# A change to a kernel

A Trainium2 kernel in raw Bass for eight cores. Each change is traced through the code before it is run; then its result is given, and at the end why.

## The inputs

From the reference program:

~~~python
D_MODEL = 1024
BATCH = 8
SEQ = 2048
DEPTH = 1
ATTN_WIDTH = 512
HEAD_DIM = 64
N_DIFF_HEADS = ATTN_WIDTH // (2 * HEAD_DIM)
CONV_WIDTH = 512
CONV_KERNEL = 31
N_BUCKETS = 32
MAX_DISTANCE = 128
Q_BLOCK = 128
LN_EPS = 1e-5
DEEPNORM_ALPHA = (2.0 * DEPTH) ** 0.25
DEEPNORM_BETA = (8.0 * DEPTH) ** -0.25
D_IN = 4 * ATTN_WIDTH + 3 * CONV_WIDTH + 2 * D_MODEL
SPLITS = (ATTN_WIDTH, 2 * ATTN_WIDTH, 3 * ATTN_WIDTH, 4 * ATTN_WIDTH,
          4 * ATTN_WIDTH + 2 * CONV_WIDTH, 4 * ATTN_WIDTH + 3 * CONV_WIDTH)
kernel_name = "hybrid_diffattn_conformer_gated_deepnorm"
def setup_inputs(seed: int = 0) -> dict:
    key = jax.random.key(seed)
    ks = jax.random.split(key, 16)
    f32 = jnp.float32
    x = jax.random.normal(ks[0], (BATCH, SEQ, D_MODEL), f32)
    w_in = jax.random.normal(ks[1], (DEPTH, D_MODEL, D_IN), f32) * D_MODEL ** -0.5
    col_scale = jnp.ones((D_IN,), f32).at[2 * ATTN_WIDTH:3 * ATTN_WIDTH].set(DEEPNORM_BETA)
    w_in = w_in * col_scale
    lambda_qk = jax.random.normal(ks[2], (DEPTH, 4, HEAD_DIM), f32) * 0.1
    subln_w = 1.0 + 0.02 * jax.random.normal(ks[3], (DEPTH, 2 * HEAD_DIM), f32)
    w_attn_proj = jax.random.normal(ks[4], (DEPTH, ATTN_WIDTH, D_MODEL), f32) * ATTN_WIDTH ** -0.5 * DEEPNORM_BETA
    conv_w = jax.random.normal(ks[5], (DEPTH, CONV_KERNEL, CONV_WIDTH), f32) * CONV_KERNEL ** -0.5
    conv_b = 0.02 * jax.random.normal(ks[6], (DEPTH, CONV_WIDTH), f32)
    conv_ln_g = 1.0 + 0.02 * jax.random.normal(ks[7], (DEPTH, CONV_WIDTH), f32)
    conv_ln_b = 0.02 * jax.random.normal(ks[8], (DEPTH, CONV_WIDTH), f32)
    w_conv_proj = jax.random.normal(ks[9], (DEPTH, CONV_WIDTH, D_MODEL), f32) * CONV_WIDTH ** -0.5 * DEEPNORM_BETA
    b_conv_proj = 0.02 * jax.random.normal(ks[10], (DEPTH, D_MODEL), f32)
    w_out = jax.random.normal(ks[11], (DEPTH, D_MODEL, D_MODEL), f32) * D_MODEL ** -0.5 * DEEPNORM_BETA
    post_ln_g = 1.0 + 0.02 * jax.random.normal(ks[12], (DEPTH, D_MODEL), f32)
    post_ln_b = 0.02 * jax.random.normal(ks[13], (DEPTH, D_MODEL), f32)
    rel_bias = 0.5 * jax.random.normal(ks[14], (N_BUCKETS, N_DIFF_HEADS), f32)
    return {"x": x, "w_in": w_in, "lambda_qk": lambda_qk, "subln_w": subln_w,
            "w_attn_proj": w_attn_proj, "conv_w": conv_w, "conv_b": conv_b,
            "conv_ln_g": conv_ln_g, "conv_ln_b": conv_ln_b, "w_conv_proj": w_conv_proj,
            "b_conv_proj": b_conv_proj, "w_out": w_out, "post_ln_g": post_ln_g,
            "post_ln_b": post_ln_b, "rel_bias": rel_bias}
~~~

## The kernel

This version passes the check below. Parts that the changes do not touch are left out, as marked.

~~~python
import math
from contextlib import ExitStack
import numpy as np
import concourse.bass as bass
import concourse.mybir as mybir
from concourse.ap import AP
from concourse.bass_utils import run_bass_kernel_spmd
F32 = mybir.dt.float32
BF16 = mybir.dt.bfloat16
AF = mybir.ActivationFunctionType
ALU = mybir.AluOpType
N_CORES = 8
# ... lines 13 to 16 left out
LN_EPS = 1e-5
# ... lines 18 to 21 left out
class _Op:
    __slots__ = ("eng", "fn", "deps", "dma", "signal", "sem_key", "sig_val", "prev_ring")
# ... lines 24 to 26 left out
        self.dma = dma
# ... lines 28 to 32 left out
class Sched:
# ... lines 34 to 42 left out
    def add(self, eng, fn, reads=(), writes=(), banks=(), dma=False, after=()):
        op = _Op(eng, fn, dma)
        deps = []
        for k in after:
            lw = self.last_write.get(k)
            if lw is not None:
                deps.append(lw)
            deps.extend(self.readers.get(k, ()))
        for r in reads:
            lw = self.last_write.get(r)
            if lw is not None:
                deps.append(lw)
        for w in writes:
            lw = self.last_write.get(w)
            if lw is not None:
                deps.append(lw)
            deps.extend(self.readers.get(w, ()))
        for b in banks:
            lt = self.bank_last.get(b)
            if lt is not None and lt.eng != eng:
                deps.append(lt)
        if eng != "pe":
            deps.extend(self.phase_deps)
        seen = set()
        for p in deps:
            if id(p) in seen or p is op:
                continue
            seen.add(id(p))
            if (not p.dma) and p.eng == eng and eng == "pe":
                continue
            p.signal = True
            op.deps.append(p)
        for r in reads:
            self.readers.setdefault(r, []).append(op)
        for w in writes:
            self.last_write[w] = op
            self.readers[w] = []
        for b in banks:
            self.bank_last[b] = op
        self.q[eng].append(op)
        return op
# ... lines 84 to 127 left out
    def emit(self):
        nc = self.nc
        with ExitStack() as es:
# ... lines 131 to 153 left out
            def run(ename):
                def body(eng):
                    waited = {}
                    for op in self.q[ename]:
# ... lines 158 to 169 left out
                        ins = op.fn(eng)
                        if op.dma:
                            ins.then_inc(sems[op.sem_key], 16)
                        elif op.signal:
                            ins.then_inc(sems[op.sem_key], 1)
# ... lines 175 to 189 left out
class Arena:
# ... lines 191 to 195 left out
    def alloc(self, name, shape, dtype):
        esz = 2 if dtype == BF16 else 4
        size = esz
        for s in shape[1:]:
            size *= s
        size = (size + 31) // 32 * 32
        assert self.p + size <= self.end, (name, self.p, size, self.end)
        self.n += 1
        t = self.nc.alloc_sbuf_tensor_at("%s_%d" % (name, self.n), list(shape), dtype, offset=self.p)
        self.p += size
        return t
    def alloc_at(self, name, shape, dtype, offset):
        self.n += 1
        return self.nc.alloc_sbuf_tensor_at("%s_%d" % (name, self.n), list(shape), dtype, offset=offset)
# ... lines 210 to 232 left out
def host_prep(inputs, T, D):
    KC = D // 128
# ... lines 235 to 265 left out
def build(T=SEQ, D=D_MODEL):
    KC = D // 128
    NTB = T // 128
    NTT = T // 512
# ... lines 270 to 272 left out
    dt_in = lambda name, shape: nc.dram_tensor(name, list(shape), F32, kind="ExternalInput").ap()
# ... lines 274 to 276 left out
    wv_d = dt_in("w_v", [128, KC, 512])
    wab_d = dt_in("w_ab", [4, 128, KC, 256])
    wgc_d = dt_in("w_gc", [128, KC, 512])
# ... lines 280 to 296 left out
    S = Sched(nc)
    A = Arena(nc, 16512, 229344)
    pdd = [nc.alloc_psum_tensor("pd%d" % i, [128, 1024], F32) for i in range(4)]
    ps = [pdd[k // 2][:, (k % 2) * 512:(k % 2) * 512 + 512] for k in range(8)]
    pd = [pdd[2], pdd[3]]
    psb = [p.bitcast(BF16) for p in ps]
    def B(i):
        return ("ps", i)
    xT = A.alloc("xT", [128, KC, T], BF16)
    oaT = A.alloc("oaT", [128, 4, T], BF16)
    upad = A.alloc("upad", [128, 4, T + 32], BF16)
    ucT = upad
    ident = A.alloc("ident", [128, 128], BF16)
# ... lines 310 to 317 left out
    convb = A.alloc("convb", [128, 4], F32)
    clng = A.alloc("clng", [128, 4], F32)
    clnb = A.alloc("clnb", [128, 4], F32)
    hg = A.alloc("hg", [128, 4], F32)
    hb = A.alloc("hb", [128, 4], F32)
    qg = A.alloc("qg", [128, 4], F32)
    qb = A.alloc("qb", [128, 4], F32)
    bcp = A.alloc("bcp", [128, KC], F32)
    wh_off = A.p
    wh = [A.alloc("wh", [128, KC, 384], BF16) for _ in range(2)]
    wv_off = A.p
    wv = A.alloc("wv", [128, KC, 512], BF16)
    wab_off = A.p
    wab = [A.alloc("wab", [128, KC, 256], BF16) for _ in range(2)]
    w4_off = A.p
    w4 = A.alloc("w4", [128, 16, NQ, 32], BF16)
    late_off = A.p
    UW = 540
    NU4 = 2
    u4 = [A.alloc("u4", [128, 4, UW], BF16) for _ in range(NU4)]
    qT = [A.alloc("qT", [128, T], BF16) for _ in range(2)]
# ... lines 339 to 345 stand in the diff
    var_sb = A.alloc("var_sb", [128, 512], F32)
    rstd_c = A.alloc("rstd_c", [128, 512], F32)
    NTH = 3
    th = [A.alloc("th", [128, 512], F32) for _ in range(NTH)]
    NPT = 4
    pT2 = [A.alloc("pT", [128, 2, 512], BF16) for _ in range(NPT)]
    BT8 = A.alloc("BT8", [128, 4, 2, 128], BF16)
# ... lines 353 to 362 left out
    NSGA = 4
    sga = [A.alloc("sga", [128, 512], F32) for _ in range(NSGA)]
    end_att = A.p
    A.p = ycf_off
# ... lines 367 to 374 left out
    A.p = end_att
    table_keys = ["lamt", "lamp0", "lamp1", "relb", "relb1", "ohs"] + [("lhsg", h) for h in range(4)] + \
                 [("btf", i) for i in range(2)] + [("grep", i) for i in range(2)] + [("gfar", i) for i in range(2)]
    def load_wh(h, k=None):
        s = h % 2
        if k is None:
            S.add("pool", lambda e: e.dma_start(out=wh[s][:, :, :], in_=wh_d[h]), writes=[("wh", s)] + [("whc", s, kk) for kk in range(4)], dma=True)
        else:
            S.add("pool", lambda e: e.dma_start(out=wh[s][:, 2 * k:2 * k + 2, :], in_=wh_d[h][:, 2 * k:2 * k + 2, :]),
                  writes=[("whc", s, k)], dma=True)
    def wh_keys(h):
        return [("wh", h % 2)] + [("whc", h % 2, k) for k in range(4)]
    def load_wab(m):
        S.add("pool", lambda e: e.dma_start(out=wab[m % 2][:, :, :], in_=wab_d[m]), writes=[("wab", m % 2)], dma=True)
    def load_xT(t, k=None):
        if k is None:
            S.add("pool", lambda e: e.dma_start(out=xT[:, :, t * 512:(t + 1) * 512], in_=xt_d[t]), writes=[("xT", t)], dma=True)
        else:
            S.add("pool", lambda e: e.dma_start(out=xT[:, 2 * k:2 * k + 2, t * 512:(t + 1) * 512], in_=xt_d[t][:, 2 * k:2 * k + 2, :]),
                  writes=[("xTc", k)], dma=True)
    def xT_keys(t):
        return [("xT", t)] + ([("xTc", k) for k in range(4)] if t == 0 else [])
    S.add("dve", lambda e: e.memset(identf[:, :], 1.0), writes=["identf"])
# ... lines 398 to 412 stand in the diff
             (convw, convw_d, "convw"), (convb, convb_d, "convb"), (clng, clng_d, "clng"), (clnb, clnb_d, "clnb"),
             (bcp, bcp_d, "bcp")]
    for tt, src, key in small:
        if len(tt.shape) == 3:
            S.add("sp", (lambda tt=tt, src=src: lambda e: e.dma_start(out=tt[:, :, :], in_=src[:, :, :]))(), writes=[key], dma=True)
        else:
            S.add("sp", (lambda tt=tt, src=src: lambda e: e.dma_start(out=tt[:, :], in_=src))(), writes=[key], dma=True)
    S.add("dve", lambda e: e.tensor_copy(ident[:, :], identf[:, :]), reads=["identf"], writes=["ident"])
# ... lines 421 to 428 left out
    for i in range(NU4):
# ... lines 430 to 434 left out
    S.add("dve", lambda e: e.tensor_scalar(out=subw8[:, :], in0=subw8[:, :], scalar1=0.5 * (1.0 - LAMBDA_INIT), scalar2=None,
                                           op0=ALU.mult), reads=["subw8"], writes=["subw8"])
    S.add("dve", lambda e: e.tensor_tensor(out=lamp[:, 0:64], in0=lamt[:, 0:64], in1=lamt[:, 64:128], op=ALU.mult),
          reads=["lamt"], writes=["lamp0"])
    S.add("dve", lambda e: e.tensor_tensor(out=lamp[:, 64:128], in0=lamt[:, 128:192], in1=lamt[:, 192:256], op=ALU.mult),
# ... lines 440 to 444 left out
    S.add("act", lambda e: e.activation(out=lams[:, 2:4], in_=lams[:, 0:2], func=AF.Exp), reads=["lams0", "lams1"],
          writes=["lams2"])
    S.add("dve", lambda e: e.scalar_tensor_tensor(out=neglam[:, :], in0=lams[:, 3:4], scalar=-LAMBDA_INIT, in1=lams[:, 2:3],
                                                  op0=ALU.add, op1=ALU.subtract), reads=["lams2"], writes=["neglam"])
    def late_tables():
        S.add("dve", lambda e: e.tensor_scalar(out=convw[:, :, :], in0=convw[:, :, :], scalar1=0.5, scalar2=None, op0=ALU.mult),
              reads=["convw"], writes=["convw"])
        S.add("dve", lambda e: e.tensor_tensor(out=w4[:, :, :, :].rearrange("p g q c -> p (g q) c"),
                                               in0=eye32[:, :].unsqueeze(1).to_broadcast([128, 16 * NQ, 32]),
                                               in1=convw[:, :, :].rearrange("p g q -> p (g q)").unsqueeze(2).to_broadcast([128, 16 * NQ, 32]),
                                               op=ALU.mult),
              reads=[("eye32", q) for q in range(4)] + ["convw"], writes=["w4"])
# ... lines 457 to 462 stand in the diff
        return "act" if evac_rr[0] % 2 == 0 else "dve"
    def copy_on(eng, out, in_):
        if eng == "act":
            return lambda e: e.copy(out=out, in_=in_)
        return lambda e: e.tensor_copy(out, in_)
    def mm_fm(w, c0, t, bank, keys):
        def mm(e):
            ins = None
            for c in range(KC):
                ins = e.matmul(ps[bank][:, :], w[:, c, c0:c0 + 128], xT[:, c, t * 512:(t + 1) * 512],
                               start=(c == 0), stop=(c == KC - 1))
            return ins
        S.add("pe", mm, reads=keys + xT_keys(t), banks=[B(bank)])
    def sink_qk(buf, key, h, t, bank, eng):
        S.add(eng, copy_on(eng, buf[h % 2][:, t * 512:(t + 1) * 512], ps[bank][:, :]), writes=[(key, h % 2, t)], banks=[B(bank)])
    def qk_unit(which, h, t, bank, eng):
        mm_fm(wh[h % 2], 0 if which == "qT" else 128, t, bank, wh_keys(h))
        sink_qk(qT if which == "qT" else kT, which, h, t, bank, eng)
    pcount = [0]
    def rot_bank():
        pcount[0] += 1
        return 4 + (pcount[0] - 1) % 4
    def v_unit(n):
        bank = rot_bank()
        def mm(e):
            ins = None
# ... lines 489 to 495 stand in the diff
    bt8_pending = []
    def flush_bt8():
        while bt8_pending:
            bt8_pending.pop(0)()
    def g_step(h):
        gb = 2 + h % 2
        flush_bt8()
        S.add("pe", lambda e: e.matmul(ps[gb][:, 0:384], lhsg[h][:, :], ohs[:, :], start=True, stop=True),
              reads=[("lhsg", h), "ohs"], banks=[B(gb)])
        S.add("dve", lambda e: e.tensor_copy(grep[h % 2][:, 383:384], ps[gb][:, 382:383]), writes=[("gfar", h % 2)], banks=[B(gb)])
        S.add("dve", lambda e: e.tensor_scalar(out=grep[h % 2][:, 0:383], in0=ps[gb][:, 0:383], scalar1=grep[h % 2][:, 383:384], scalar2=None,
                                               op0=ALU.subtract), reads=[("gfar", h % 2)], writes=[("grep", h % 2)], banks=[B(gb)])
        S.add("sp", lambda e: e.dma_start(out=gscr.ap()[h * 128:(h + 1) * 128, :], in_=grep[h % 2][:, :]),
              reads=[("grep", h % 2), ("gfar", h % 2)], writes=[("gscr", h)], dma=True)
        for dist in range(2):
            src = AP(gscr, h * 128 * 384 + dist * 128 + 127, [[383, 128], [1, 128]])
            S.add("sp", (lambda src=src, dist=dist: lambda e: e.dma_start(out=btf[dist][:, :], in_=src))(), reads=[("gscr", h)],
                  writes=[("btf", dist)], dma=True)
            bt8_pending.append((lambda dist=dist: lambda: S.add(
                "dve", lambda e: e.tensor_scalar(out=BT8[:, h, dist, :], in0=btf[dist][:, :], scalar1=8.0, scalar2=None, op0=ALU.mult),
                reads=[("btf", dist)], writes=[("BT8", h, dist)]))())
    for k in range(4):
# ... lines 518 to 541 stand in the diff
        return (thc[0] - 1) % NTH
    sgac = {}
    def ga_unit(h, t):
        s = len(sgac) % NSGA
        sgac[(h, t)] = s
# ... lines 547 to 567 stand in the diff
        sl = u4c[0] % NU4
        u4c[0] += 1
        u4slot[(t, cc)] = sl
        for gl in range(4):
            for sh in range(4):
                w = UW if sh < 3 else UW - 1
                S.add("sp", lambda e, gl=gl, sh=sh, w=w: e.dma_start(
                    out=u4[sl][32 * sh:32 * sh + 32, gl, 0:w],
                    in_=upad[32 * gl:32 * gl + 32, cc, t * 512 + sh:t * 512 + sh + w]),
                    reads=["upad0"] + [("u", cc, tt) for tt in range(max(0, t - 1), t + 1)],
                    writes=[("u4", sl, gl, sh)], dma=True)
    conv_order = [(t, cc) for t in range(NTT) for cc in range(4)]
    def conv_unit(t, cc):
        sl = u4slot[(t, cc)]
        def cv(e):
            ins = None
            for q in range(NQ):
                for gl in range(4):
                    ins = e.matmul(ps[FB][32 * gl:32 * gl + 32, :], w4[:, 4 * cc + gl, q, :],
# ... lines 587 to 597 stand in the diff
    def mean_unit(t):
        def stats(e):
            ins = None
            for cc in range(4):
                ins = e.matmul(ps[FB][:, :], onesdiv[:, :], ybf[:, cc, :], start=(cc == 0), stop=(cc == 3))
# ... lines 603 to 647 stand in the diff
    wcp = A.alloc_at("wcp", [128, 4, D], BF16, w4_off)
# ... lines 649 to 662 stand in the diff
        out = []
        for t in range(NTT):
# ... lines 665 to 680 stand in the diff
        out = []
        na, nb = len(a), len(b)
        i = j = 0
        while i < na or j < nb:
            if j >= nb or (i < na and i * nb <= j * na):
                out.append(a[i])
                i += 1
            else:
                out.append(b[j])
                j += 1
        return out
    def chain(*fs):
# ... lines 693 to 719 stand in the diff
        return ACCB[a // 3], (a % 3) * 130, (a % 3 == 0)
    def emit_scores(i):
        h, t, j = steps[i]
        r = j - 4 * t if j >= 4 * t else 0
        c0 = r * 128
        ncol = 512 - c0
        sb = [4 + (i % 2) * 2, 5 + (i % 2) * 2]
        hs = h % 2
        def sc(e):
            ins = None
            for c in range(2):
                pr = slice(c * 64, (c + 1) * 64)
                ins = e.matmul(ps[sb[c]][:, 0:ncol], kT[hs][pr, j * 128:(j + 1) * 128],
                               qT[hs][pr, t * 512 + c0:(t + 1) * 512], start=True, stop=True)
            for c in range(2):
                for dist in range(2):
                    qb_ = j + dist
                    if qb_ < 4 * t or qb_ >= 4 * t + 4:
                        continue
                    off = (qb_ - 4 * t) * 128 - c0
# ... lines 740 to 746 stand in the diff
        pdv = pd[i % 2][:, :].rearrange("p (c n) -> p c n", c=2)
        S.add("act", lambda e: e.activation(out=pT2[pi][:, :, 0:ncol], in_=pdv[:, :, 0:ncol], func=AF.Exp, scale=SCALE),
              writes=[("pT", pi)], banks=[B(sb[0]), B(sb[1])])
        info[i] = (r, c0, pi)
    def emit_pv(i):
        h, t, j = steps[i]
        r, c0, pi = info.pop(i)
        def pv(e):
            ins = None
            for c in range(2):
                for rr in range(r, 4):
                    bank, col, first = acc_loc(c, rr)
                    ins = e.matmul(ps[bank][:, col:col + 130], pT2[pi][:, c, rr * 128 - c0:(rr + 1) * 128 - c0],
                                   vaug[:, j, h, :], start=(j == 0 and first), stop=(j == 4 * t + rr), skip_group_check=True)
            return ins
        S.add("pe", pv, reads=[("pT", pi), ("v", j), ("vones", j)], banks=[B(b) for b in ACCB])
        if j == 4 * t + 3:
            tile_epilogue(h, t)
    def tile_epilogue(h, t):
# ... lines 766 to 769 left out
        for bi, bank in enumerate(ACCB):
# ... lines 771 to 780 left out
        for rr in range(4):
# ... lines 782 to 794 left out
            chunks.append(c_od)
        def c_rstd():
            S.add("dve", lambda e: e.tensor_scalar(out=rstd[ob][:, :], in0=ssq[ob][:, :], scalar1=1.0 / 128.0, scalar2=LN_EPS,
                                                   op0=ALU.mult, op1=ALU.add),
# ... lines 799 to 801 left out
        chunks.append(c_rstd)
        chunks.extend([None, None])
        for rr in range(4):
            def c_fin(rr=rr):
                S.add("dve", lambda e: e.scalar_tensor_tensor(out=oab[tb][:, rr, :], in0=od[ob][:, rr, :], scalar=rstd[ob][:, rr:rr + 1],
                                                              in1=subw8[:, :], op0=ALU.mult, op1=ALU.mult),
                      reads=[("rstd", ob), ("od", ob, rr), "subw8"], writes=[("oab", tb, rr)])
            chunks.append(c_fin)
        def c_tr():
            def tro(e):
                ins = None
                for rr in range(4):
                    ins = e.transpose(psb[FB][:, rr * 128:(rr + 1) * 128], oab[tb][:, rr, :], ident[:, :])
                return ins
            S.add("pe", tro, reads=[("oab", tb, rr) for rr in range(4)] + ["ident"], banks=[B(FB)])
            s = sgac[(h, t)]
            S.add("dve", lambda e: e.tensor_tensor(out=oaT[:, h, t * 512:(t + 1) * 512], in0=psb[FB][:, 0:512], in1=sga[s][:, :], op=ALU.mult),
                  reads=[("sga", s)], writes=[("oaT", h, t)], banks=[B(FB)])
        deferred_tr.append((cur_step[0] + 7, c_tr))
        pending.append(chunks)
    def drain(k):
        while k > 0 and pending:
            ch = pending[0]
            f = ch.pop(0)
            if f is not None:
                f()
            k -= 1
            if not ch:
                pending.pop(0)
    def cost(i):
# ... lines 832 to 837 stand in the diff
        if i < len(steps):
            h = steps[i][0]
            if i % per_head == 0:
                for g in range(h):
                    while groups[g]:
                        groups[g].pop(0)()
                total = sum(cost(n) for n in range(i, i + per_head))
                n_units = len(groups[h])
# ... lines 846 to 868 stand in the diff
        S.emit()
        return nc
    wg.extend([A.alloc("wg", [128, KC, 256], BF16) for _ in range(5, KC)])
    wout = A.alloc("wout", [128, KC, D], BF16)
    lng_bc = A.alloc("lng", [128, D], F32)
# ... lines 874 to 884 left out
    for m in range(5, KC):
        load_wg(m)
    for c in range(KC):
        S.add("pool", lambda e, c=c: e.dma_start(out=wout[:, c, :], in_=wout_d[c * 128:(c + 1) * 128, :]), writes=[("wout", c)], dma=True)
    for tt, src, key in ((lng_bc, plg_d.partition_broadcast(128), "lng"), (lnb_bc, plb_d.partition_broadcast(128), "lnb")):
# ... lines 890 to 905 left out
    def merge_unit(m, t):
# ... lines 907 to 909 left out
        def mmC(e):
            ins = None
            for c in range(KC):
                ins = e.matmul(ps[bk[0]][:, :], wg[m][:, c, 0:128], xT[:, c, tok], start=(c == 0), stop=(c == KC - 1))
            for c in range(KC):
                ins = e.matmul(ps[bk[1]][:, :], wg[m][:, c, 128:256], xT[:, c, tok], start=(c == 0), stop=(c == KC - 1))
            for c in range(4):
                ins = e.matmul(ps[bk[2]][:, :], wap[:, c, m * 128:(m + 1) * 128], oaT[:, c, tok], start=(c == 0), stop=(c == 3))
            for c in range(4):
                ins = e.matmul(ps[bk[3]][:, :], wcp[:, c, m * 128:(m + 1) * 128], ucT[:, c, tok], start=(c == 0), stop=(c == 3))
            return ins
        S.add("pe", mmC, reads=[("wg", m), "wap", "wcp"] + [("oaT", c, t) for c in range(4)] + [("ucT", c, t) for c in range(4)],
              banks=[B(b) for b in bk])
# ... lines 923 to 933 left out
    def block_stages(n, b0):
# ... lines 935 to 960 left out
        def norm():
            S.add("act", lambda e: e.activation(out=hres[sl][:, :], in_=hres[sl][:, :], func=AF.Identity, scale=nmr[sl][:, 0:1],
                                                bias=nmr[sl][:, 1:2]),
# ... lines 964 to 971 left out
    def out_unit(t, pair):
        bk, _ = next_banks()
        mt = mergedT[t % 2]
        for i in range(2):
# ... lines 976 to 978 left out
            for hf in range(2):
                def mo(e, hf=hf, r=r, b0=b0):
                    ins = None
                    for c in range(KC):
                        ins = e.matmul(ps[b0 + hf][:, :], mt[:, c, r * 128:(r + 1) * 128], wout[:, c, hf * 512:(hf + 1) * 512],
# ... lines 984 to 1001 left out
def kernel(**inputs):
# ... lines 1003 to 1005 left out
    key = (T, D)
    if key not in _CACHE:
# ... lines 1008 to 1012 left out
~~~

## The check

Each version is built for the chip and then run in the instruction-level simulator with its race detector on. The run must end, and the outputs must be finite and agree with the reference within bounds. A version can fail by a data race, a semaphore race, a deadlock, NaN or inf, wrong values, a read of memory that it has not written, or a refusal by the build. The simulator fills memory that was never written with NaN and refuses most reads of bytes that still belong to an earlier tile.

## Change 1, to the kernel above

~~~diff
--- before.py
+++ after.py
@@ -339,7 +339,8 @@
     kT = [A.alloc("kT", [128, T], BF16) for _ in range(2)]
     vaug = A.alloc("vaug", [128, NTB, 4, 130], BF16)
     ycf_off = A.p
-    ycf = A.alloc("ycf", [128, 4, 512], F32)
+    ycf = [A.alloc("ycf", [128, 4, 512], F32), A.alloc_at("ycf", [128, 4, 512], F32, wab_off)]
+    ab_keys = [("wab", i) for i in range(2)]
     ybf = A.alloc("ybf", [128, 4, 512], BF16)
     ysq = A.alloc("ysq", [128, 4, 512], BF16)
     mean_sb = A.alloc("mean_sb", [128, 512], F32)
@@ -398,15 +399,18 @@
     S.add("pool", lambda e: e.affine_select(out=identf[:, :], in_=identf[:, :], compare_op=ALU.is_equal, fill=0.0,
                                             base=0, pattern=[[-1, 128]], channel_multiplier=1),
           reads=["identf"], writes=["identf"])
+    def load_wv(k):
+        S.add("pool", lambda e: e.dma_start(out=wv[:, 2 * k:2 * k + 2, :], in_=wv_d[:, 2 * k:2 * k + 2, :]), writes=[("wvc", k)], dma=True)
     for k in range(4):
         load_xT(0, k)
-        load_wh(0, k)
-    S.add("pool", lambda e: e.dma_start(out=wv[:, :, :], in_=wv_d[:, :, :]), writes=["wv"], dma=True)
-    for t in range(1, NTT):
-        load_xT(t)
-    load_wh(1)
+        load_wv(k)
+    load_wh(0)
+    load_xT(1)
+    load_xT(2)
     load_wab(0)
+    load_xT(3)
     load_wab(1)
+    wv_keys = [("wvc", k) for k in range(4)]
     S.add("sp", lambda e: e.dma_start(out=relb[0:32, :], in_=relb_d[:, :]), writes=["relb"], dma=True)
     S.add("sp", lambda e: e.dma_start(out=ohs[:, :], in_=oh_d[:, :]), writes=["ohs"], dma=True)
     small = [(subw8, subln_d.partition_broadcast(128), "subw8"), (lamt, lam_d.partition_broadcast(128), "lamt"),
@@ -457,6 +461,8 @@
         for dst, src, key, fac in ((hg, clng, "clng", 0.5), (hb, clnb, "clnb", 0.5), (qg, clng, "clng", 0.25), (qb, clnb, "clnb", 0.25)):
             S.add("dve", lambda e, dst=dst, src=src, fac=fac: e.tensor_scalar(out=dst[:, :], in0=src[:, :], scalar1=fac, scalar2=None,
                                                                               op0=ALU.mult), reads=[key], writes=["clnf"])
+    def do(f, *a):
+        return lambda: f(*a)
     evac_rr = [0]
     def evac_engine():
         evac_rr[0] += 1
@@ -489,7 +495,9 @@
             for c in range(KC):
                 ins = e.matmul(ps[bank][:, :], xT[:, c, n * 128:(n + 1) * 128], wv[:, c, :], start=(c == 0), stop=(c == KC - 1))
             return ins
-        S.add("pe", mm, reads=["wv"] + xT_keys(n // 4), banks=[B(bank)])
+        S.add("pe", mm, reads=wv_keys + xT_keys(n // 4), banks=[B(bank)])
+        sink_v(n, bank)
+    def sink_v(n, bank):
         eng = evac_engine()
         S.add(eng, copy_on(eng, vaug[:, n, :, 0:128], ps[bank][:, :].rearrange("p (h e) -> p h e", h=4)),
               writes=[("v", n)], banks=[B(bank)])
@@ -518,24 +526,32 @@
         def mm0(e, k=k):
             ins = None
             for c in (2 * k, 2 * k + 1):
-                for mi in range(2):
-                    ins = e.matmul(ps[4 + mi][:, :], wh[0][:, c, mi * 128:(mi + 1) * 128], xT[:, c, 0:512],
+                for n in range(4):
+                    ins = e.matmul(ps[4 + n][:, :], xT[:, c, n * 128:(n + 1) * 128], wv[:, c, :],
                                    start=(c == 0), stop=(c == KC - 1))
             return ins
-        S.add("pe", mm0, reads=[("whc", 0, k), ("xTc", k)], banks=[B(4), B(5)])
-    sink_qk(qT, "qT", 0, 0, 4, "dve")
-    sink_qk(kT, "kT", 0, 0, 5, "act")
-    pcount[0] = 2
-    for t in range(NTT):
-        if t > 0:
-            qk_unit("qT", 0, t, rot_bank(), "dve")
-            qk_unit("kT", 0, t, rot_bank(), "act")
+        S.add("pe", mm0, reads=[("wvc", k), ("xTc", k)], banks=[B(4 + n) for n in range(4)])
+    for n in range(4):
+        sink_v(n, 4 + n)
+    qk_unit("qT", 0, 0, rot_bank(), "dve")
+    qk_unit("kT", 0, 0, rot_bank(), "act")
+    g_step(0)
+    for t in range(1, NTT):
+        qk_unit("qT", 0, t, rot_bank(), "dve")
+        qk_unit("kT", 0, t, rot_bank(), "act")
         for n in range(4 * t, 4 * t + 4):
             v_unit(n)
         g_step(t)
-    flush_bt8()
-    late_tables()
     FB = 3
+    cur_step = [0]
+    late = []
+    def later(k, f):
+        late.append((cur_step[0] + k, f))
+    def run_late(upto):
+        for due, f in list(late):
+            if due <= upto:
+                late.remove((due, f))
+                f()
     thc = [0]
     def next_th():
         thc[0] += 1
@@ -547,21 +563,23 @@
         i = next_th()
         mm_fm(wh[h % 2], 256, t, FB, wh_keys(h))
         S.add("act", lambda e: e.activation(out=th[i][:, :], in_=ps[FB][:, :], func=AF.Tanh, scale=0.5), writes=[("th", i)], banks=[B(FB)])
-        S.add("dve", lambda e: e.scalar_tensor_tensor(out=sga[s][:, :], in0=th[i][:, :], scalar=1.0, in1=ps[FB][:, :],
-                                                      op0=ALU.add, op1=ALU.mult),
-              reads=[("th", i)], writes=[("sga", s)], banks=[B(FB)])
+        later(1, lambda: S.add("dve", lambda e: e.scalar_tensor_tensor(out=sga[s][:, :], in0=th[i][:, :], scalar=1.0, in1=ps[FB][:, :],
+                                                                       op0=ALU.add, op1=ALU.mult),
+                               reads=[("th", i)], writes=[("sga", s)], banks=[B(FB)]))
     bth = {}
     def b_unit(m, t):
         i = next_th()
         bth[(m, t)] = i
-        mm_fm(wab[m % 2], 0, t, FB, [("wab", m % 2)])
-        S.add("act", lambda e: e.activation(out=th[i][:, :], in_=ps[FB][:, :], func=AF.Tanh, scale=0.5), writes=[("th", i)], banks=[B(FB)])
+        bank = rot_bank()
+        mm_fm(wab[m % 2], 0, t, bank, [("wab", m % 2)])
+        S.add("act", lambda e: e.activation(out=th[i][:, :], in_=ps[bank][:, :], func=AF.Tanh, scale=0.5), writes=[("th", i)], banks=[B(bank)])
     def a_unit(m, t):
         i = bth[(m, t)]
-        mm_fm(wab[m % 2], 128, t, FB, [("wab", m % 2)])
+        bank = rot_bank()
+        mm_fm(wab[m % 2], 128, t, bank, [("wab", m % 2)])
         S.add("dve", lambda e: e.scalar_tensor_tensor(out=upad[:, m, 30 + t * 512:30 + (t + 1) * 512], in0=th[i][:, :], scalar=1.0,
-                                                      in1=ps[FB][:, :], op0=ALU.add, op1=ALU.mult),
-              reads=[("th", i)], writes=[("u", m, t)], banks=[B(FB)])
+                                                      in1=ps[bank][:, :], op0=ALU.add, op1=ALU.mult),
+              reads=[("th", i)], writes=[("u", m, t)], banks=[B(bank)])
     u4c = [0]
     u4slot = {}
     def load_u4(t, cc):
@@ -587,11 +605,17 @@
                                    u4[sl][:, gl, 4 * q:4 * q + 512], start=(q == 0), stop=(q == NQ - 1))
             return ins
         S.add("pe", cv, reads=["w4", ("u4z", sl)] + [("u4", sl, gl, sh) for gl in range(4) for sh in range(4)], banks=[B(FB)])
-        S.add("dve", lambda e: e.tensor_scalar(out=ycf[:, cc, :], in0=ps[FB][:, :], scalar1=convb[:, cc:cc + 1], scalar2=None, op0=ALU.add),
-              reads=["convb"], writes=[("ycf", cc)], banks=[B(FB)], after=table_keys)
-        S.add("pool", lambda e: e.tensor_copy(ybf[:, cc, :], ycf[:, cc, :]), reads=[("ycf", cc)], writes=[("ybf", cc)], after=table_keys)
-        S.add("act", lambda e: e.activation(out=ysq[:, cc, :], in_=ycf[:, cc, :], func=AF.Square),
-              reads=[("ycf", cc)], writes=[("ysq", cc)], after=table_keys)
+        yb = ycf[t % 2]
+        yk = ("ycf", t % 2, cc)
+        def evict():
+            S.add("dve", lambda e: e.tensor_scalar(out=yb[:, cc, :], in0=ps[FB][:, :], scalar1=convb[:, cc:cc + 1], scalar2=None, op0=ALU.add),
+                  reads=["convb"], writes=[yk], banks=[B(FB)], after=table_keys + ab_keys if t < 2 else [])
+        def casts():
+            S.add("pool", lambda e: e.tensor_copy(ybf[:, cc, :], yb[:, cc, :]), reads=[yk], writes=[("ybf", cc)], after=table_keys if t == 0 else [])
+            S.add("act", lambda e: e.activation(out=ysq[:, cc, :], in_=yb[:, cc, :], func=AF.Square),
+                  reads=[yk], writes=[("ysq", cc)], after=table_keys if t == 0 else [])
+        later(1, evict)
+        later(2, casts)
         nxt = conv_order.index((t, cc)) + NU4
         if nxt < len(conv_order):
             load_u4(*conv_order[nxt])
@@ -603,45 +627,66 @@
             return ins
         S.add("pe", stats, reads=[("ybf", cc) for cc in range(4)] + ["onesdiv"], banks=[B(FB)])
         S.add("act", lambda e: e.copy(out=mean_sb[:, :], in_=ps[FB][:, :]), writes=["mean_sb"], banks=[B(FB)])
-        S.add("dve", lambda e: e.tensor_tensor(out=var_sb[:, :], in0=mean_sb[:, :], in1=mean_sb[:, :], op=ALU.mult),
-              reads=["mean_sb"], writes=["var_sb"])
+        later(1, lambda: S.add("dve", lambda e: e.tensor_tensor(out=var_sb[:, :], in0=mean_sb[:, :], in1=mean_sb[:, :], op=ALU.mult),
+                               reads=["mean_sb"], writes=["var_sb"]))
     def var_unit(t):
+        yb = ycf[t % 2]
         def stats(e):
             ins = None
             for cc in range(4):
                 ins = e.matmul(ps[FB][:, :], onesdiv[:, :], ysq[:, cc, :], start=(cc == 0), stop=(cc == 3))
             return ins
         S.add("pe", stats, reads=[("ysq", cc) for cc in range(4)] + ["onesdiv"], banks=[B(FB)])
-        S.add("dve", lambda e: e.scalar_tensor_tensor(out=var_sb[:, :], in0=ps[FB][:, :], scalar=LN_EPS, in1=var_sb[:, :],
-                                                      op0=ALU.add, op1=ALU.subtract),
-              reads=["var_sb"], writes=["var_sb"], banks=[B(FB)])
-        S.add("act", lambda e: e.activation(out=var_sb[:, :], in_=var_sb[:, :], func=AF.Ln), reads=["var_sb"], writes=["var_sb"])
-        S.add("act", lambda e: e.activation(out=rstd_c[:, :], in_=var_sb[:, :], func=AF.Exp, scale=-0.5),
-              reads=["var_sb"], writes=["rstd_c"])
+        def variance():
+            S.add("dve", lambda e: e.scalar_tensor_tensor(out=var_sb[:, :], in0=ps[FB][:, :], scalar=LN_EPS, in1=var_sb[:, :],
+                                                          op0=ALU.add, op1=ALU.subtract),
+                  reads=["var_sb"], writes=["var_sb"], banks=[B(FB)])
+        def root():
+            S.add("act", lambda e: e.activation(out=var_sb[:, :], in_=var_sb[:, :], func=AF.Ln), reads=["var_sb"], writes=["var_sb"])
+            S.add("act", lambda e: e.activation(out=rstd_c[:, :], in_=var_sb[:, :], func=AF.Exp, scale=-0.5),
+                  reads=["var_sb"], writes=["rstd_c"])
+        def centre(cc):
+            S.add("dve", lambda e: e.tensor_tensor(out=yb[:, cc, :], in0=yb[:, cc, :], in1=mean_sb[:, :], op=ALU.subtract),
+                  reads=["mean_sb"], writes=[("ycf", t % 2, cc)])
+        def scale(cc):
+            S.add("pool", lambda e: e.tensor_tensor(out=yb[:, cc, :], in0=yb[:, cc, :], in1=rstd_c[:, :], op=ALU.mult),
+                  reads=["rstd_c"], writes=[("ycf", t % 2, cc)])
+        def act(cc):
+            j = next_th()
+            S.add("act", lambda e: e.activation(out=th[j][:, :], in_=yb[:, cc, :], func=AF.Tanh, scale=hg[:, cc:cc + 1], bias=hb[:, cc:cc + 1]),
+                  reads=[("ycf", t % 2, cc), "clnf"], writes=[("th", j)])
+            later(1, lambda: affine(cc))
+            later(2, lambda: silu(cc, j))
+        def affine(cc):
+            S.add("dve", lambda e: e.tensor_scalar(out=yb[:, cc, :], in0=yb[:, cc, :], scalar1=qg[:, cc:cc + 1], scalar2=qb[:, cc:cc + 1],
+                                                   op0=ALU.mult, op1=ALU.add), reads=["clnf"], writes=[("ycf", t % 2, cc)])
+        def silu(cc, j):
+            S.add("dve", lambda e: e.scalar_tensor_tensor(out=ucT[:, cc, t * 512:(t + 1) * 512], in0=th[j][:, :], scalar=1.0, in1=yb[:, cc, :],
+                                                          op0=ALU.add, op1=ALU.mult),
+                  reads=[("th", j), ("ycf", t % 2, cc)], writes=[("ucT", cc, t)],
+                  after=[("u", cc, tt) for tt in range(max(0, t - 1), t + 1)])
+        later(1, variance)
+        later(2, root)
         for cc in range(4):
-            S.add("dve", lambda e, cc=cc: e.tensor_tensor(out=ycf[:, cc, :], in0=ycf[:, cc, :], in1=mean_sb[:, :], op=ALU.subtract),
-                  reads=["mean_sb"], writes=[("ycf", cc)])
-    def gc_unit(t, cc):
+            later(1 + cc, do(centre, cc))
+            later(4 + cc, do(scale, cc))
+            later(5 + cc, do(act, cc))
+    def gc_unit(t, cc, rot=False):
         i = next_th()
         u = ucT[:, cc, t * 512:(t + 1) * 512]
-        mm_fm(wv, cc * 128, t, FB, ["wgc"])
-        S.add("act", lambda e: e.activation(out=th[i][:, :], in_=ps[FB][:, :], func=AF.Tanh, scale=0.5), writes=[("th", i)], banks=[B(FB)])
-        S.add("dve", lambda e: e.scalar_tensor_tensor(out=th[i][:, :], in0=th[i][:, :], scalar=1.0, in1=ps[FB][:, :],
-                                                      op0=ALU.add, op1=ALU.mult),
-              reads=[("th", i)], writes=[("th", i)], banks=[B(FB)])
-        S.add("pool", lambda e: e.tensor_tensor(out=ycf[:, cc, :], in0=ycf[:, cc, :], in1=rstd_c[:, :], op=ALU.mult),
-              reads=["rstd_c"], writes=[("ycf", cc)])
-        j = next_th()
-        S.add("act", lambda e: e.activation(out=th[j][:, :], in_=ycf[:, cc, :], func=AF.Tanh, scale=hg[:, cc:cc + 1], bias=hb[:, cc:cc + 1]),
-              reads=[("ycf", cc), "clnf"], writes=[("th", j)])
-        S.add("dve", lambda e: e.tensor_scalar(out=ycf[:, cc, :], in0=ycf[:, cc, :], scalar1=qg[:, cc:cc + 1], scalar2=qb[:, cc:cc + 1],
-                                               op0=ALU.mult, op1=ALU.add), reads=["clnf"], writes=[("ycf", cc)])
-        S.add("dve", lambda e: e.scalar_tensor_tensor(out=ycf[:, cc, :], in0=th[j][:, :], scalar=1.0, in1=ycf[:, cc, :],
-                                                      op0=ALU.add, op1=ALU.mult),
-              reads=[("th", j)], writes=[("ycf", cc)])
-        S.add("dve", lambda e: e.tensor_tensor(out=u, in0=ycf[:, cc, :], in1=th[i][:, :], op=ALU.mult),
-              reads=[("ycf", cc), ("th", i)], writes=[("ucT", cc, t)],
-              after=[("u", cc, tt) for tt in range(max(0, t - 1), t + 1)])
+        bank = rot_bank() if rot else FB
+        mm_fm(wv, cc * 128, t, bank, ["wgc"])
+        S.add("act", lambda e: e.activation(out=th[i][:, :], in_=ps[bank][:, :], func=AF.Tanh, scale=0.5), writes=[("th", i)], banks=[B(bank)])
+        def fin():
+            S.add("dve", lambda e: e.scalar_tensor_tensor(out=th[i][:, :], in0=th[i][:, :], scalar=1.0, in1=ps[bank][:, :],
+                                                          op0=ALU.add, op1=ALU.mult),
+                  reads=[("th", i)], writes=[("th", i)], banks=[B(bank)])
+            S.add("dve", lambda e: e.tensor_tensor(out=u, in0=u, in1=th[i][:, :], op=ALU.mult),
+                  reads=[("th", i)], writes=[("ucT", cc, t)])
+        if rot:
+            fin()
+        else:
+            later(1, fin)
     wg_off = [wh_off + k * KC * 512 for k in range(3)] + [wv_off, wv_off + KC * 512]
     wg = [A.alloc_at("wg", [128, KC, 256], BF16, off) for off in wg_off]
     wap = A.alloc_at("wap", [128, 4, D], BF16, wab_off)
@@ -649,14 +694,12 @@
     def load_wg(m, after=()):
         S.add("pool", lambda e: e.dma_start(out=wg[m][:, :, :], in_=wg_d[m]), writes=[("wg", m)], dma=True, after=after)
     def load_wgc():
-        S.add("pool", lambda e: e.dma_start(out=wv[:, :, :], in_=wgc_d[:, :, :]), writes=["wgc"], dma=True, after=["wv"])
+        S.add("pool", lambda e: e.dma_start(out=wv[:, :, :], in_=wgc_d[:, :, :]), writes=["wgc"], dma=True, after=wv_keys)
     def load_wap():
         S.add("pool", lambda e: e.dma_start(out=wap[:, :, :], in_=wap_d), writes=["wap"], dma=True,
-              after=[("wab", 0), ("wab", 1)])
+              after=[("ycf", 1, cc) for cc in range(4)])
     def load_wcp():
         S.add("pool", lambda e: e.dma_start(out=wcp[:, :, :], in_=wcp_d), writes=["wcp"], dma=True, after=["w4"])
-    def do(f, *a):
-        return lambda: f(*a)
     torder = (3, 0, 2, 1)
     LOOK = 2
     def qk_units(h):
@@ -665,16 +708,10 @@
             out.append(do(qk_unit, "kT", h, t, FB, "dve"))
             out.append(do(qk_unit, "qT", h, t, FB, "act"))
         return out
-    def ba_units(m):
-        out = []
-        for t in range(NTT):
-            out.append(do(b_unit, m, t))
-            out.append(do(a_unit, m, t))
-        return out
     def conv_units(t):
         return [do(conv_unit, t, cc) for cc in range(4)] + [do(mean_unit, t), do(var_unit, t)]
-    def gc_units(t):
-        return [do(gc_unit, t, cc) for cc in range(4)]
+    def gc_units(t, rot=False):
+        return [do(gc_unit, t, cc, rot) for cc in range(4)]
     def ga_units(h):
         return [do(ga_unit, h, t) for t in torder]
     def spread(a, b):
@@ -693,27 +730,38 @@
         return lambda: [f() for f in fs]
     def tail_of(units, f):
         return units[:-1] + [chain(units[-1], f)]
-    rest = []
+    for m in range(4):
+        for t in range(NTT):
+            b_unit(m, t)
+            a_unit(m, t)
+            if m == 0 and t == 1:
+                flush_bt8()
+            if m == 1 and t == 0:
+                load_wab(2)
+            if m == 2 and t == 0:
+                load_wab(3)
+                load_wgc()
+                load_wh(1)
+        if m == 0:
+            late_tables()
+        if m < NU4:
+            load_u4(0, m)
+    wh_all = [("wh", 0), ("wh", 1)]
     groups = [
-        spread(ga_units(0), tail_of(ba_units(0), do(load_wab, 2)) + tail_of(ba_units(1), do(load_wab, 3))) + qk_units(1),
-        spread(tail_of(ga_units(1), do(load_wh, 3)), ba_units(2) + tail_of(ba_units(3), chain(do(load_u4, 0, 0), do(load_u4, 0, 1), load_wap)))
-        + qk_units(2),
-        spread(ga_units(2), qk_units(3)) + conv_units(0) + gc_units(0) + conv_units(1),
-        spread(tail_of(ga_units(3), chain(*[do(load_wg, m, [("wh", 0), ("wh", 1)] + [("whc", s, k) for s in range(2) for k in range(4)])
-                                            for m in range(3)])),
-               gc_units(1) + conv_units(2) + gc_units(2) + tail_of(conv_units(3), load_wcp)),
+        spread(conv_units(0), spread(ga_units(0), qk_units(1))),
+        spread(conv_units(1), spread(ga_units(1), qk_units(2))),
+        spread(conv_units(2), spread(ga_units(2), qk_units(3))),
+        spread(conv_units(3), spread(ga_units(3), gc_units(0) + gc_units(1))),
     ]
-    groups[0][0] = chain(groups[0][0], load_wgc)
-    groups[0][4] = chain(groups[0][4])
-    groups[1][0] = chain(do(load_wh, 2), groups[1][0])
-    rest = tail_of(gc_units(3), chain(do(load_wg, 3, ["wgc"]), do(load_wg, 4, ["wgc"])))
+    groups[1][1] = chain(do(load_wh, 2), groups[1][1])
+    groups[2][1] = chain(do(load_wh, 3), groups[2][1])
+    rest = gc_units(2, True) + gc_units(3, True)
     steps = [(h, t, j) for h in range(4) for t in torder for j in range(4 * t + 4)]
     ptc = [0]
     tcount = [0]
     info = {}
     pending = []
     deferred_tr = []
-    cur_step = [0]
     ACCB = [0, 1, 2]
     def acc_loc(c, rr):
         a = c * 4 + rr
@@ -740,7 +788,8 @@
                     ins = e.matmul(ps[sb[c]][:, off:off + 128], ident[:, :], BT8[:, h, dist, :], start=False, stop=True,
                                    skip_group_check=True)
             return ins
-        S.add("pe", sc, reads=[("kT", hs, j // 4), ("qT", hs, t), ("BT8", h, 0), ("BT8", h, 1), "ident"],
+        near = [("BT8", h, dist) for dist in range(2) if 4 * t <= j + dist < 4 * t + 4]
+        S.add("pe", sc, reads=[("kT", hs, j // 4), ("qT", hs, t), "ident"] + near,
               banks=[B(sb[0]), B(sb[1])])
         pi = ptc[0] % NPT
         ptc[0] += 1
@@ -832,6 +881,7 @@
         h, t, j = steps[i]
         return 0.35 + 0.65 * min(4, 4 * t + 4 - j) / 4
     done = 0.0
+    last_unit = [-2]
     per_head = len(steps) // 4
     for i in range(len(steps) + LOOK):
         cur_step[0] = i
@@ -846,23 +896,38 @@
                 done = 0.0
             done += cost(i)
             emit_scores(i)
-        if deferred_tr and deferred_tr[0][0] <= i:
+        first = LOOK <= i < len(steps) + LOOK and steps[i - LOOK][2] == 0
+        due = i < len(steps) and groups[h] and (n_units - len(groups[h]) + 0.5) * total < done * n_units
+        gap = i - last_unit[0]
+        if deferred_tr and deferred_tr[0][0] <= i and gap >= 2:
             deferred_tr.pop(0)[1]()
-        elif i < len(steps) and groups[h] and (n_units - len(groups[h])) * total < done * (n_units + 0.999):
+            last_unit[0] = i - 1
+        elif due and gap >= 2 or i < len(steps) and first and groups[h] and gap >= 2:
             groups[h].pop(0)()
+            last_unit[0] = i
         if i >= LOOK:
             emit_pv(i - LOOK)
             drain(4)
-    for g in range(4):
-        while groups[g]:
-            groups[g].pop(0)()
+        run_late(i)
+        if i == len(steps) - 12:
+            for m in range(3):
+                load_wg(m, wh_all)
+    cur_step[0] += 1
+    assert not any(groups[:3])
+    for f in groups[3]:
+        f()
     drain(10 ** 6)
+    run_late(10 ** 6)
     for f in rest[:2]:
         f()
     while deferred_tr:
         deferred_tr.pop(0)[1]()
     for f in rest[2:]:
         f()
+    load_wap()
+    load_wcp()
+    load_wg(3, ["wgc"])
+    load_wg(4, ["wgc"])
     S.soft_barrier()
     A.p = late_off
     if _DBG.get("stop") == "B":
~~~

### Trace

1. The diff, in order.
- `ycf` becomes two buffers. The second sits at `wab_off`.
- The prologue loads `wv` in chunks, and `load_wh(1)` moves later.
- `do` moves up. `v_unit` splits off `sink_v`. The first matmuls fill banks 4 to 7 with V.
- `later`/`run_late` defer evictions. `b_unit`/`a_unit` use rotating banks.
- The conv, mean, var and gc units are rewritten with deferred steps. SiLU and gate now meet in `ucT`.
- `load_wap` waits on `ycf` 1. The a/b units move into the prologue. There are new `groups` and `rest`.
- `emit_scores` reads only the near `BT8`. The main loop gains `gap`, `first` and a weight load at `i == len(steps) - 12`. The tail changes.

2. Space. `ycf[1]` is 4*512*4 = 8192 bytes. The two `wab` are 2*8*256*2 = 8192 bytes. `alloc_at` leaves `A.p` alone, so the late layout is unchanged. The first write of `ycf[1]` (t = 1) carries `after=table_keys + ab_keys if t < 2 else []`, which parses as the sum or the empty list, so it waits for all `wab` readers. These were emitted in the prologue. `wap` waits for the last writes and readers of `("ycf", 1, cc)`. This closes.

3. Prologue. `mm0` reads `("wvc", k)` and `("xTc", k)` and fills banks 4 to 7, and `sink_v` drains them by bank order. `load_wh(0)` writes `("wh", 0)` and all `whc` keys, which `wh_keys(0)` reads. `load_wh(1)` comes in the trip m = 2, before the head 0 units that need it. `load_wab(2)` is issued after `b_unit`/`a_unit` (1, 0), when all m = 0 readers are recorded. `load_wab(3)` is issued after m = 2 has begun, when the m = 1 readers are recorded. `load_wgc` waits on `wv_keys`, whose readers are the finished V units. This closes.

4. Near biases. `near` keeps dist where 4t <= j + dist < 4t + 4, the same test that the matmul loop uses to skip. `flush_bt8` runs in trip m = 0, t = 1, before any score. This closes.

5. Does FB survive until its deferred eviction? A unit at step i has its `later(1)` run at the end of i + 1. The next unit needs `gap >= 2`. A transpose sets `last_unit[0] = i - 1`, but its own DVE read is emitted at once, so a unit at i + 1 is safe. Inside the loop FB holds, provided the groups empty themselves in time.

6. Do they empty? Each group has 18 units (6 conv/mean/var, 4 ga, 8 others). A head has 40 steps, with tile lengths 16, 4, 12, 8. Each tile loses 0.1625 + 0.325 + 0.4875 = 0.975 of cost, so total = 40 - 3.9 = 36.1. Unit k is due when done > (k + 0.5)*36.1/18 = (k + 0.5)*2.0056. By hand for head 0, pops come at local steps 1, 3, 5, 7, 9, 11, 13, 16, 18, 21, 23. A transpose due at 24 goes at 25, so k = 11 pops at 26. The transpose at 28 is followed by k = 12 at 29, then 31, 33, 35, 37, 39. All 18 are popped.

7. Head 3 starts with a transpose left at local 1 and another at 8. Pops then come at 2, 4, 6, 9, 11, 13, 15, 17, 19, 21, and after that as in head 0: 23, 26, 29, 31, 33, 35, 37, 39. The group empties, and the tail loop over `groups[3]` has nothing to do.

8. The order inside group 3. `spread` with 6 and 12 places conv units at indices 0, 3, 6, 9, 12, 15. The inner `spread(ga_units(3), gc 8)` places ga at inner positions 0, 3, 6, 9. Inner position 9 is outer index 14. So ga units are at outer indices 1, 5, 10, 14, and the last one, `ga_unit(3, 1)`, pops at local 33, i = 153. By the due rule alone, k = 14 needs done > 29.08, and done after local 31 is 29.075, so it cannot come before local 32. The `first` bonus falls at locals 2, 18, 22, 34 and does not change that.

9. The new load: `if i == len(steps) - 12` is i = 148, local 28. It runs `load_wg(m, wh_all)` for m = 0, 1, 2. Does an unread `wh` remain there? `wg[0..2]` start at `wh_off + k * KC * 512`, so they cover bytes 0 to 12288 from `wh_off`. `wh[1]` covers 6144 to 12288 (8*384*2 = 6144 each). Head 3 uses `wh[3 % 2] = wh[1]`, which `wg[1]` (4096 to 8192) and `wg[2]` (8192 to 12288) overwrite.

10. Is the later read ordered? The DMA's `after` collects the writers and readers of `("wh", 0)` and `("wh", 1)` recorded by step 148. The last ga among them is index 10, at local 23. `ga_unit(3, 1)`, emitted at step 153, runs `mm_fm(wh[h % 2], 256, ...)` and reads `wh_keys(3)`. The last write of `("wh", 1)` is still `load_wh(3)`, since `load_wg` writes only `("wg", m)`. No dependency joins the DMA and these matmuls either way. They are on different queues, and the DMA can start five steps earlier. The PE would read part or all of the gate weights in place of head 3's. This is a data race in SBUF.

11. Deferred conv work at the end. `var_unit(3)` is index 15, i = 155. Its `act(cc)` are due at 160, 161, 162, 163, and the loop ends at 161. The single `run_late(10 ** 6)` walks `list(late)`, a copy. `act(2)` and `act(3)` run from that copy and append `affine` and `silu` to `late`, and nothing runs these afterwards. So `ucT[:, 2:4, 1536:2048]` keeps raw GLU data, which `gc_unit(3, 2)` and `gc_unit(3, 3)` multiply by the gate. Values would be finite and wrong, seen only in the output comparison.

12. The `th` rotation with `NTH = 3`: for t = 0, acts come at 40 to 43 and the next th-using unit, a ga, at 44. Act 3 reuses act 0's slot after `silu(0)` at 42. The ga at 44 takes act 1's slot after `silu(1)` at 43. This closes there.

13. Weighing. Two faults are found. The unordered `wg[1]`/`wg[2]` DMA write against the last ga matmul's read of `wh[1]` is met while the simulator runs, with its race detector on. The lost SiLU steps show only when outputs are compared. No build refusal or wait cycle appears in the printed lines. The forecast is a data race first, with wrong values behind it.

Verdict before the run: it fails with a data race (chance of passing: 4 in 100).

### Result

The version read memory that it had not written, or went out of bounds.

~~~text
RuntimeError: Attempt to read data for sbuf tensor wh_22_64 (id: 27) accessed memory that's potentially conflicting with
  - wg_82_124 (line 209, 
~~~

## Trying a fix

Step 10 found it: the message's `wh_22_64` is a `wh` tile read by `ga_unit(3, 1)` after a load into the overlapping `wg_82_124`, placed by `alloc_at` (line 209, where the text is cut). The loads must follow that last reader. Step 11's lost steps are mended too.

~~~diff
--- before.py
+++ after.py
@@ -752,5 +752,6 @@
         spread(conv_units(1), spread(ga_units(1), qk_units(2))),
         spread(conv_units(2), spread(ga_units(2), qk_units(3))),
-        spread(conv_units(3), spread(ga_units(3), gc_units(0) + gc_units(1))),
+        spread(conv_units(3), spread(tail_of(ga_units(3), chain(*[do(load_wg, m, wh_all) for m in range(3)])),
+                                     gc_units(0) + gc_units(1))),
     ]
     groups[1][1] = chain(do(load_wh, 2), groups[1][1])
@@ -910,7 +911,4 @@
             drain(4)
         run_late(i)
-        if i == len(steps) - 12:
-            for m in range(3):
-                load_wg(m, wh_all)
     cur_step[0] += 1
     assert not any(groups[:3])
@@ -918,5 +916,7 @@
         f()
     drain(10 ** 6)
-    run_late(10 ** 6)
+    while late:
+        run_late(cur_step[0])
+        cur_step[0] += 1
     for f in rest[:2]:
         f()
~~~

Chained to `ga_unit(3, 1)`, the three loads are recorded after every `wh` reader and wait for them all. The tail now advances one step at a time from 162, so `silu(0)` at 162 precedes `act(3)` at 163, which reuses its `th` slot, and the last `silu` runs at 165. No space is added. The remaining risk is a further fault that the first stop hid, in left-out lines or the long deferred chains. Chance of passing: 85 in 100.

The patched version passed the check.

The pass confirms the patched version as a whole. No run tested the load move or the tail loop alone, and it was not run on a chip. The patch cures both faults and gives up only the fixed issue point at i = 148, now i = 153. One place stays fragile: `for f in groups[3]:` would run units on `FB` without their deferred evictions, though the trace's count leaves that group empty.

## Why change 1 failed

The rule that decides: `after=wh_all` collects only accesses already recorded, and a later reader waits only on its own keys, so a load into aliased bytes must be added behind the old tensor's last reader. The missing edge comes from the code, the refusal from the stated check. Before the change the same three loads were chained with `tail_of` behind `ga_units(3)`.

The tail needs a second rule, which no run shows failing: deferred steps must run in due order until none is left. The single walk over `list(late)` dropped what `act(2)` and `act(3)` appended.

A chip could be harmed too (not run): the Trainium skill's architecture page says engines synchronise only through semaphores, and none holds this matmul's weights in place.

The trace in hindsight. Steps 8 to 10 reached the cause, and their counts hold: entry 14, local 33, 4096 and 6144 bytes. The missing order that step 10 calls "a data race in SBUF" is real. The forecast of the class went wrong in step 13 and the verdict, which rank the race first. It was assumed that the race detector would speak before the check on who owns the bytes.

The printed check says that the simulator "refuses most reads of bytes that still belong to an earlier tile", and the message speaks of a read of potentially conflicting memory. Here the read uses an old name for bytes that a new tensor overlays, which fits that refusal. Which detector fires first was never tested against that text.

Step 11's second fault also recounts correctly. It missed a further effect of the same walk: `act(3)` stands before `silu(0)`, due at 162, in the list and reuses its `th` slot, so the values for `cc` = 0 would be wrong too. No run shows either of these two effects of the tail. The patched version has neither, because its tail advances `cur_step[0]` one step at a time until `late` is empty.

To carry over. When a load into aliased SBUF moves to a fixed step, list every later-emitted reader of the old tensor, since `after` sees only recorded ones. When such a reader exists through the old tensor's name, weigh the check for another tile's data before the race detector.
